# A change to a kernel

A Trainium2 kernel in Tile. Each change is traced through the code before it is run; then its result is given, and at the end why.

## The inputs

From the reference program:

~~~python
D_MODEL = 2048
BATCH = 1
SEQ = 256
DEPTH = 2
CHUNK = 64
EPS = 1e-6
D_POOL = D_MODEL // 2
POOL_WINDOWS = (2, 4, 8, 16)
N_POOL_GROUPS = len(POOL_WINDOWS)
POOL_GROUP = D_POOL // N_POOL_GROUPS
D_CONV = D_MODEL // 2
CONV_K = 31
D_AB_IN = D_POOL + 2 * D_CONV
D_SHORT = D_MODEL
SHORT_K = 3
D_FF = 4 * D_MODEL
N_EVEN = (DEPTH + 1) // 2
N_ODD = DEPTH // 2
kernel_name = "hybrid_pool_conformer_shortconv_trunk"
_drawn_inputs = setup_inputs
def setup_inputs(seed: int = 0) -> dict:
    key = jax.random.key(seed)
    ks = jax.random.split(key, 20)
    f32 = jnp.float32
    def nrm(k, shape, scale):
        return jax.random.normal(k, shape, f32) * scale
    def gain(k, shape):
        return 1.0 + 0.02 * jax.random.normal(k, shape, f32)
    return {
        "x": jax.random.normal(ks[0], (BATCH, SEQ, D_MODEL), f32),
        "mix_pre_g": gain(ks[1], (DEPTH, D_MODEL)),
        "mix_post_g": gain(ks[2], (DEPTH, D_MODEL)),
        "ffn_pre_g": gain(ks[3], (DEPTH, D_MODEL)),
        "ffn_post_g": gain(ks[4], (DEPTH, D_MODEL)),
        "ab_w_in": nrm(ks[5], (N_EVEN, D_MODEL, D_AB_IN), D_MODEL ** -0.5),
        "pool_w": nrm(ks[6], (N_EVEN, N_POOL_GROUPS, POOL_GROUP, POOL_GROUP), POOL_GROUP ** -0.5),
        "pool_scale": 1.0 + 0.1 * jax.random.normal(ks[7], (N_EVEN, D_POOL), f32),
        "conv_w": nrm(ks[8], (N_EVEN, CONV_K, D_CONV), CONV_K ** -0.5),
        "conv_b": nrm(ks[9], (N_EVEN, D_CONV), 0.02),
        "conv_ln_g": gain(ks[10], (N_EVEN, D_CONV)),
        "conv_ln_b": nrm(ks[11], (N_EVEN, D_CONV), 0.02),
        "ab_w_out": nrm(ks[12], (N_EVEN, D_POOL + D_CONV, D_MODEL), (D_POOL + D_CONV) ** -0.5),
        "sc_w_in": nrm(ks[13], (N_ODD, D_MODEL, 3 * D_SHORT), D_MODEL ** -0.5),
        "sc_conv_w": nrm(ks[14], (N_ODD, SHORT_K, D_SHORT), SHORT_K ** -0.5),
        "sc_w_out": nrm(ks[15], (N_ODD, D_SHORT, D_MODEL), D_SHORT ** -0.5),
        "ffn_w1": nrm(ks[16], (DEPTH, D_MODEL, D_FF), D_MODEL ** -0.5),
        "ffn_w2": nrm(ks[17], (DEPTH, D_FF, D_MODEL), D_FF ** -0.5),
    }
def setup_inputs(seed=0):
    import zlib
    import numpy as np
    out = dict(_drawn_inputs(seed))
    spreads = {}
    factors = {'ffn_pre_g': 2.874,
     'ffn_post_g': 3.341,
     'conv_ln_g': 14.47,
     'conv_ln_b': 14.358,
     'mix_post_g': 2.958,
     'pool_scale': 5.002}
    for name, (base, spread) in spreads.items():
        noise = np.random.default_rng([zlib.crc32(name.encode()), seed]).standard_normal(out[name].shape)
        drawn = base * np.exp(spread * noise) if base else spread * noise
        out[name] = __import__('jax').numpy.asarray(drawn.astype(out[name].dtype))
    for name, factor in factors.items():
        out[name] = (out[name] * factor).astype(out[name].dtype)
    return out
~~~

## The kernel

This version passes the check below.

~~~python
from contextlib import ExitStack
import numpy as np
import concourse.bass as bass
import concourse.tile as tile
from concourse import mybir
from concourse.masks import make_identity
from concourse._compat import with_exitstack
F32 = mybir.dt.float32
F32R = mybir.dt.float32r
BF16 = mybir.dt.bfloat16
AF = mybir.ActivationFunctionType
ALU = mybir.AluOpType
P = 128
D = 2048
T = 256
NT = T // P
KT = D // P
CB = 512
NCB = D // CB
DFF = 4 * D
DP = D // 2
PG = DP // 4
CONV_K = 31
HALO = CONV_K - 1
WINDOWS = (2, 4, 8, 16)
EPS = 1e-6
@with_exitstack
def trunk_kernel(
    ctx: ExitStack,
    tc: tile.TileContext,
    x, mix_pre_g, mix_post_g, ffn_pre_g, ffn_post_g, ab_w_in, pool_w, pool_scale,
    conv_w, conv_b, conv_ln_g, conv_ln_b, ab_w_out, sc_w_in, sc_conv_w, sc_w_out,
    ffn_w1, ffn_w2, pool_win, inv_cnt, out,
):
    nc = tc.nc
    pe, act, dve, pool = nc.tensor, nc.scalar, nc.vector, nc.gpsimd
    cst = ctx.enter_context(tc.tile_pool(name="cst", bufs=1))
    wp = ctx.enter_context(tc.tile_pool(name="wp", bufs=9))
    xp = ctx.enter_context(tc.tile_pool(name="xp", bufs=4))
    ap_ = ctx.enter_context(tc.tile_pool(name="ap", bufs=3))
    mp = ctx.enter_context(tc.tile_pool(name="mp", bufs=2))
    tp = ctx.enter_context(tc.tile_pool(name="tp", bufs=6))
    sp = ctx.enter_context(tc.tile_pool(name="sp", bufs=8))
    ps_g = ctx.enter_context(tc.tile_pool(name="ps_g", bufs=4, space=bass.MemoryType.PSUM))
    ps_t = ctx.enter_context(tc.tile_pool(name="ps_t", bufs=2, space=bass.MemoryType.PSUM))
    ps_c = ctx.enter_context(tc.tile_pool(name="ps_c", bufs=2, space=bass.MemoryType.PSUM))
    uid = [0]
    def nm(s):
        uid[0] += 1
        return f"{s}_{uid[0]}"
    def t512(shape=(P, CB), dt=F32):
        return tp.tile(list(shape), dt, tag="t512", name=nm("t"))
    def small(n=1):
        return sp.tile([P, n], F32, tag="sm", name=nm("sm"), padded_shape=[P, 4])
    def psg():
        return ps_g.tile([P, CB], F32, tag="g", name=nm("pg"))
    def pst():
        return ps_t.tile([P, CB], F32, tag="t", name=nm("pt"))
    xs = [cst.tile([P, D], F32, tag=f"x{t}", name=f"x{t}") for t in range(NT)]
    def load_x(t, c):
        cs = slice(c * CB, (c + 1) * CB)
        nc.sync.dma_start(xs[t][:, cs], x[t * P : (t + 1) * P, cs])
    ident = cst.tile([P, P], F32, tag="ident", name="ident")
    make_identity(nc, ident)
    ones = cst.tile([P, P], F32, tag="ones", name="ones")
    pool.memset(ones, 1.0 / DP)
    eps_t = cst.tile([P, 1], F32, tag="eps", name="eps_t")
    pool.memset(eps_t, EPS)
    par = cst.tile([P, 96 + 48 + 248], F32, tag="par", name="par")
    offs = {}
    def par_load(keyed, col, eng=pool):
        rows = t512()[:, :P]
        n = 0
        for key, v in keyed:
            offs.setdefault(key, col + n)
            eng.dma_start(rows[n : n + v.shape[0], :], v)
            n += v.shape[0]
        def tr():
            p = pst()
            pe.transpose(p[:, :n], rows[:n, :], ident[:n, :n])
            act.copy(par[:, col : col + n], p[:, :n])
        return tr
    def chan_rows(src):
        return src.rearrange("l (k p) -> (l k) p", p=P)
    def pcol(key, i):
        o = offs[key] + i
        return par[:, o : o + 1]
    specs = []
    def add_seg(w, k0, nk, c0):
        ids = []
        for k in range(k0, k0 + nk, 2):
            specs.append(
                (w[k * P : (k + 2) * P, c0 : c0 + CB].rearrange("(j p) n -> p j n", p=P), 2)
            )
            ids.append(len(specs) - 1)
        return ids
    seg = {}
    w0 = ab_w_in[0]
    for key, c0 in (("v0", DP), ("g0", 2 * DP), ("v1", DP + CB), ("g1", 2 * DP + CB),
                    ("u0", 0), ("u1", CB)):
        seg[key] = add_seg(w0, 0, KT, c0)
    seg["pw"] = []
    for h in range(2):
        specs.append((pool_w[0, 2 * h : 2 * h + 2].rearrange("g (c p) e -> p (g c) e", p=P), 4))
        seg["pw"].append(len(specs) - 1)
    for h in range(2):
        for cb in range(2):
            seg.setdefault(f"o{cb}a", []).extend(add_seg(ab_w_out[0], 4 * h, 4, cb * CB))
    for cb in (2, 3):
        seg[f"o{cb}a"] = add_seg(ab_w_out[0], 0, 8, cb * CB)
    for cb in (2, 3, 0, 1):
        seg[f"o{cb}b"] = add_seg(ab_w_out[0], 8, 8, cb * CB)
    NE = 8
    def add_ffn(l):
        for e in range(NE):
            for c in range(2):
                seg[f"f1_{l}_{e}_{c}"] = add_seg(ffn_w1[l], 0, KT, (2 * e + c) * CB)
            for cb in range(NCB):
                seg[f"f2_{l}_{e}_{cb}"] = add_seg(ffn_w2[l], 8 * e, 8, cb * CB)
    add_ffn(0)
    for j in range(4):
        for key, c0 in (("C", D), ("u", 2 * D), ("B", 0)):
            seg[f"s{key}{j}"] = add_seg(sc_w_in[0], 0, KT, c0 + j * CB)
    for cb in range(NCB):
        seg[f"so{cb}"] = add_seg(sc_w_out[0], 0, KT, cb * CB)
    add_ffn(1)
    pool_lo = set()
    for key in ("f1_0_0_0", "sC0", "f1_1_0_0"):
        pool_lo |= set(range(seg[key][0], seg[key][0] + 9))
    wt = {}
    nxt = [0]
    lo_eng = [lambda i: dve]
    def prep_to(i):
        while nxt[0] <= min(i, len(specs) - 1):
            src, nj = specs[nxt[0]]
            raw = wp.tile([P, 2 * CB], F32, tag="raw", name=nm("raw"), bufs=4)
            nc.sync.dma_start(raw.rearrange("p (j n) -> p j n", j=nj), src)
            hi = wp.tile([P, 2 * CB], F32R, tag="whi", name=nm("whi"))
            lo = wp.tile([P, 2 * CB], F32R, tag="wlo", name=nm("wlo"))
            act.copy(hi, raw)
            (pool if nxt[0] in pool_lo else lo_eng[0](nxt[0])).tensor_tensor(lo, raw, hi.bitcast(F32), ALU.subtract)
            wt[nxt[0]] = (hi, lo)
            nxt[0] += 1
    AHEAD = 8
    bg = []
    def run_bg(n=7):
        while bg and n > 0:
            bg.pop(0)()
            n -= 1
    tasks = []
    def later(d, fn):
        tasks.append([d, fn])
    def tick():
        run_bg()
        for task in tasks:
            task[0] -= 1
        while True:
            due = [task for task in tasks if task[0] <= 0]
            if not due:
                break
            tasks.remove(due[0])
            due[0][1]()
    def mms(ps, lhs, ids, k0, start, stop):
        prep_to(ids[-1])
        n = 2 * len(ids)
        for i, c in enumerate(ids):
            if i and i % 2 == 0:
                tick()
            hi, lo = wt[c]
            for j in range(2):
                k = 2 * i + j
                lh, ll = lhs(k0 + k)
                wh = hi[:, j * CB : (j + 1) * CB]
                wl = lo[:, j * CB : (j + 1) * CB]
                pe.matmul(ps, lh, wh, start=start and k == 0, stop=False)
                pe.matmul(ps, lh, wl, start=False, stop=False)
                pe.matmul(ps, ll, wh, start=False, stop=stop and k == n - 1)
        tick()
    def ahead(ids, t):
        n = len(ids)
        prep_to(ids[-1] + (AHEAD // 2 if t == 0 else AHEAD))
    def split_cols(p, col0, dst, scale_cols):
        hi, lo = dst
        for j in range(4):
            pj = p[:, j * P : (j + 1) * P]
            act.activation(hi[:, col0 + j, :], pj, AF.Copy, scale=scale_cols[j])
        for j in range(4):
            pj = p[:, j * P : (j + 1) * P]
            dve.scalar_tensor_tensor(
                lo[:, col0 + j, :], pj, scale_cols[j], hi[:, col0 + j, :].bitcast(F32),
                ALU.mult, ALU.subtract,
            )
    def split_plain(src, hi, lo):
        act.copy(hi, src)
        dve.tensor_tensor(lo, src, hi.bitcast(F32), ALU.subtract)
    def transpose4(src, p):
        for j in range(4):
            pe.transpose(p[:, j * P : (j + 1) * P], src[:, j * P : (j + 1) * P], ident)
    xT = {}
    def new_xT(t):
        for h in range(2):
            xT[t, h] = (
                xp.tile([P, 8, P], F32R, tag="xh", name=nm("xh")),
                xp.tile([P, 8, P], F32R, tag="xl", name=nm("xl")),
            )
    def lhs_x(t):
        def f(k):
            hi, lo = xT[t, k // 8]
            return hi[:, k % 8, :], lo[:, k % 8, :]
        return f
    def norm_chunk(t, c, gkey, gbase):
        p = pst()
        transpose4(xs[t][:, c * CB : (c + 1) * CB], p)
        split_cols(p, 4 * (c % 2), xT[t, c // 2], [pcol(gkey, gbase + 4 * c + j) for j in range(4)])
    def sumsq(parts):
        s = small()
        dve.tensor_reduce(s, parts, mybir.AxisListType.X, ALU.add)
        return s
    def row_ssq(t):
        parts = small(4)
        for c in range(4):
            junk = tp.tile([P, CB], BF16, tag="junk", name=nm("junk"), bufs=2)
            act.activation(junk, xs[t][:, c * CB : (c + 1) * CB], AF.Square,
                           accum_out=parts[:, c : c + 1])
        v = small()
        dve.tensor_scalar(v, sumsq(parts), 1.0 / D, EPS, ALU.mult, ALU.add)
        return v
    def rsqrt(v, y=None, root=None):
        s = small()
        if root:
            root(s)
        else:
            act.activation(s, v, AF.Sqrt)
        y = y or small()
        dve.reciprocal(y, s)
        h = small()
        dve.scalar_tensor_tensor(h, y, v, y, ALU.mult, ALU.mult)
        dve.tensor_scalar(h, h, -0.5, 1.5, ALU.mult, ALU.add)
        dve.tensor_tensor(y, y, h, ALU.mult)
        return y
    ms, rr, nparts = {}, {}, {}
    def row_scale(t):
        rr[t] = sp.tile([P, 1], F32, tag="rr", name=nm("rr"), bufs=4)
        rsqrt(row_ssq(t), rr[t])
    def post_gain(src, l, cb):
        g = mp.tile([P, CB], F32, tag="gp", name=nm("gp"))
        nc.sync.dma_start(g, src[l, cb * CB : (cb + 1) * CB].partition_broadcast(P))
        return g
    def close_row(t, s, nxt_gain, final=False):
        if not final:
            new_xT(t)
        for c in range(4):
            cs = slice(c * CB, (c + 1) * CB)
            if final and c == 0:
                for q in (slice(0, CB // 2), slice(CB // 2, CB)):
                    dve.scalar_tensor_tensor(xs[t][:, q], ms[t][:, q], s, xs[t][:, q],
                                             ALU.mult, ALU.add)
                    nc.sync.dma_start(out[t * P : (t + 1) * P, q], xs[t][:, q])
                continue
            dve.scalar_tensor_tensor(xs[t][:, cs], ms[t][:, cs], s, xs[t][:, cs], ALU.mult, ALU.add)
            if final:
                nc.sync.dma_start(out[t * P : (t + 1) * P, cs], xs[t][:, cs])
            else:
                later(2 + (c + 1) // 2, lambda c=c: norm_chunk(t, c, *nxt_gain))
    for t in range(NT):
        new_xT(t)
    first = par_load((("mix_pre", chan_rows(mix_pre_g)),), 0, act)
    ps_v = [psg(), psg()]
    def first_mm(t, i):
        lhs = lhs_x(t)
        hi, lo = wt[seg["v0"][i]]
        for k in (2 * i, 2 * i + 1):
            lh, ll = lhs(k)
            sl = slice((k % 2) * CB, (k % 2 + 1) * CB)
            pe.matmul(ps_v[t], lh, hi[:, sl], start=k == 0, stop=False)
            pe.matmul(ps_v[t], lh, lo[:, sl], start=False, stop=False)
            pe.matmul(ps_v[t], ll, hi[:, sl], start=False, stop=k == KT - 1)
    def first_norm(t, c):
        norm_chunk(t, c, "mix_pre", 0)
    first()
    for c in range(NCB):
        load_x(0, c)
        if c == 0:
            prep_to(0)
        load_x(1, c)
        first_norm(0, c)
        first_norm(1, c)
        for i in (2 * c, 2 * c + 1):
            prep_to(i)
            for t in range(NT):
                first_mm(t, i)
    rest = [
        par_load((("ffn_pre", chan_rows(ffn_pre_g)), ("conv_b", chan_rows(conv_b)),
                  ("ln_g", chan_rows(conv_ln_g)), ("ln_b", chan_rows(conv_ln_b)),
                  ("pool_scale", chan_rows(pool_scale))), 32),
        par_load((("scw", chan_rows(sc_conv_w[0])),), 96),
        par_load((("cw", chan_rows(conv_w[0])[:124]),), 144),
        par_load((("cw2", chan_rows(conv_w[0])[124:]),), 268),
    ]
    for t in range(NT):
        row_scale(t)
    for i, tr in enumerate(rest):
        later(1 + i, tr)
    pp = mp.tile([P, 8, HALO + T], F32, tag="m", name="pp")
    pool.memset(pp[:, :, :HALO], 0.0)
    cs_ = mp.tile([P, 8, T], F32, tag="m", name="cs_")
    def conv_half(h):
        accs = [ps_c.tile([P, 2, T], F32, tag="c", name=nm("acc")) for _ in range(2)]
        for k in range(CONV_K):
            for i in range(4):
                def op(k=k, i=i):
                    ct = 4 * h + i
                    a = accs[i // 2][:, i % 2, :]
                    src = pp[:, ct, k : k + T]
                    wcol = pcol("cw", k * 8 + ct)
                    if k == 0:
                        dve.tensor_scalar(a, src, wcol, pcol("conv_b", ct), ALU.mult, ALU.add)
                    else:
                        dve.scalar_tensor_tensor(a, src, wcol, a, ALU.mult, ALU.add)
                bg.append(op)
        for i in range(2):
            bg.append(lambda i=i: act.copy(cs_[:, 4 * h + 2 * i : 4 * h + 2 * i + 2, :], accs[i]))
    def gate_t(h, t, gl):
        p = pst()
        transpose4(gl, p)
        act.copy(
            pp[:, 4 * h : 4 * h + 4, HALO + t * P : HALO + (t + 1) * P],
            p.rearrange("p (c n) -> p c n", c=4),
        )
        if t == NT - 1:
            conv_half(h)
    uh, ul = {}, {}
    yT = {}
    pd_, pwin, icnt = {}, [], {}
    def load_pool():
        for s in range(2):
            raw = wp.tile([P, 2 * CB], F32, tag="raw", name=nm("rw"), bufs=4)
            nc.sync.dma_start(raw, pool_win[:, s * 1024 : (s + 1) * 1024])
            w = ap_.tile([P, 2 * CB], F32R, tag="ah" if s == 0 else "al", name=nm("pwin"))
            act.copy(w, raw)
            pwin.append(w)
    def pool_sum(g):
        ic = t512((P, T))
        nc.sync.dma_start(ic, inv_cnt[g * T : (g + 1) * T].partition_broadcast(P))
        p = pst()
        for c in range(2):
            ct = 2 * g + c
            o = p[:, c * T : (c + 1) * T]
            n = 0
            for s in range(2):
                for m in (uh[s], ul[s]):
                    pe.matmul(o, m[:, ct * P : (ct + 1) * P], pwin[s][:, g * T : (g + 1) * T],
                              start=n == 0, stop=n == 3)
                    n += 1
        pd = t512((P, 2, T))
        dve.tensor_tensor(
            pd, p.rearrange("p (c n) -> p c n", c=2),
            ic.unsqueeze(1).to_broadcast([P, 2, T]), ALU.mult,
        )
        ph = tp.tile([P, 2, T], F32R, tag="ph", name=nm("ph"), bufs=2)
        pl = tp.tile([P, 2, T], F32R, tag="pl", name=nm("pl"), bufs=2)
        split_plain(pd, ph, pl)
        pd_[g] = (ph, pl)
    def new_yT(i):
        yT[i] = (
            xp.tile([P, 4, T], F32R, tag="xh", name=nm("yh")),
            xp.tile([P, 4, T], F32R, tag="xl", name=nm("yl")),
        )
    def pool_mix(g):
        ph, pl = pd_[g]
        wh, wl = wt[seg["pw"][g // 2]]
        if g % 2 == 0:
            new_yT(g // 2)
        yh, yl = yT[g // 2]
        q = pst()
        for e in range(2):
            o = q[:, e * T : (e + 1) * T]
            n = 0
            for c in range(2):
                base = ((g % 2) * 2 + c) * 256 + e * P
                sh, sl_ = wh[:, base : base + P], wl[:, base : base + P]
                for a, b in ((sh, ph), (sl_, ph), (sh, pl)):
                    pe.matmul(o, a, b[:, c, :], start=n == 0, stop=n == 5)
                    n += 1
            kt = 2 * g + e
            sc = pcol("pool_scale", kt)
            act.activation(yh[:, kt % 4, :], o, AF.Copy, scale=sc)
            dve.scalar_tensor_tensor(yl[:, kt % 4, :], o, sc, yh[:, kt % 4, :].bitcast(F32),
                                     ALU.mult, ALU.subtract)
    vps = {}
    for t in range(NT):
        vps[t] = ps_v[t]
    for key in ("g0", "v1", "g1", "u0", "u1"):
        h = int(key[1])
        ids = seg[key]
        if key == "g0":
            lo_eng[0] = lambda i: pool
        if key == "u0":
            load_pool()
        for t in range(NT):
            ahead(ids, t)
            ps = psg()
            mms(ps, lhs_x(t), ids, 0, True, True)
            if key[0] == "v":
                vps[t] = ps
            elif key[0] == "g":
                sg = t512()
                act.activation(sg, ps, AF.Sigmoid, scale=rr[t])
                gl = t512()
                dve.scalar_tensor_tensor(gl, vps[t], rr[t], sg, ALU.mult, ALU.mult)
                later(1, lambda h=h, t=t, gl=gl: gate_t(h, t, gl))
            else:
                if h == 0:
                    uh[t] = ap_.tile([P, DP], F32R, tag="ah", name=nm("uh"))
                    ul[t] = ap_.tile([P, DP], F32R, tag="al", name=nm("ul"))
                sl = slice(h * CB, (h + 1) * CB)
                act.activation(uh[t][:, sl], ps, AF.Copy, scale=rr[t])
                dve.scalar_tensor_tensor(
                    ul[t][:, sl], ps, rr[t], uh[t][:, sl].bitcast(F32), ALU.mult, ALU.subtract
                )
        if key[0] == "u":
            prep_to(seg["pw"][-1])
            for i in range(2):
                later(1 + i, lambda g=2 * h + i: pool_sum(g))
                later(3 + i, lambda g=2 * h + i: pool_mix(g))
    def lhs_y(t):
        def f(k):
            hi, lo = yT[k // 4]
            return hi[:, k % 4, t * P : (t + 1) * P], lo[:, k % 4, t * P : (t + 1) * P]
        return f
    def ln_stats(t):
        xc = cs_[:, :, t * P : (t + 1) * P]
        mean = pst()[:, :P]
        for ct in range(8):
            pe.matmul(mean, ones, xc[:, ct, :], start=ct == 0, stop=ct == 7)
        dve.tensor_tensor(xc, xc, mean.unsqueeze(1).to_broadcast([P, 8, P]), ALU.subtract)
        sqs = []
        for h in range(2):
            sq = t512((P, 4, P))
            act.activation(sq, xc[:, 4 * h : 4 * h + 4, :], AF.Square)
            sqs.append(sq)
        later(1, lambda: ln_apply(t, xc, sqs))
    def ln_apply(t, xc, sqs):
        tsl = slice(t * P, (t + 1) * P)
        var = pst()[:, :P]
        for ct in range(8):
            pe.matmul(var, ones, sqs[ct // 4][:, ct % 4, :], start=ct == 0, stop=ct == 7)
        v = t512((P, P))
        dve.tensor_scalar(v, var, EPS, None, ALU.add)
        s = t512((P, P))
        act.activation(s, v, AF.Sqrt)
        y = t512((P, P))
        dve.reciprocal(y, s)
        dve.tensor_tensor(v, v, y, ALU.mult)
        dve.tensor_tensor(v, v, y, ALU.mult)
        dve.tensor_scalar(v, v, -0.5, 1.5, ALU.mult, ALU.add)
        dve.tensor_tensor(y, y, v, ALU.mult)
        dve.tensor_tensor(xc, xc, y.unsqueeze(1).to_broadcast([P, 8, P]), ALU.mult)
        for h in range(2):
            z = t512((P, 4, P))
            for i in range(4):
                ct = 4 * h + i
                dve.tensor_scalar(z[:, i, :], xc[:, ct, :], pcol("ln_g", ct), pcol("ln_b", ct),
                                  ALU.mult, ALU.add)
            sg = t512((P, 4, P))
            act.activation(sg, z, AF.Sigmoid)
            if t == NT - 1 and h == 1:
                warm = small()
                act.activation(warm, sg[:, 0, 0:1], AF.Sqrt)
            dve.tensor_tensor(z, z, sg, ALU.mult)
            hi, lo = yT[2 + h]
            split_plain(z, hi[:, :, tsl], lo[:, :, tsl])
    def mix_evac(t, cb, ps, gp, parts):
        junk = tp.tile([P, CB], BF16, tag="junk", name=nm("junk"), bufs=2)
        i = nparts[t] = nparts.get(t, -1) + 1
        act.activation(junk, ps, AF.Square, accum_out=parts[t][:, i % 4 : i % 4 + 1])
        dve.tensor_tensor(ms[t][:, cb * CB : (cb + 1) * CB], ps, gp, ALU.mult)
    def mix_close(t, parts, nxt_gain, final=False):
        base = small()
        dve.tensor_scalar(base, sumsq(parts[t][:, :3]), 1.0 / D, EPS, ALU.mult, ALU.add)
        last = parts[t][:, 3:4]
        v = small()
        dve.scalar_tensor_tensor(v, last, 1.0 / D, base, ALU.mult, ALU.add)
        r = rsqrt(v, root=lambda s: act.activation(s, last, AF.Sqrt, bias=base, scale=1.0 / D))
        close_row(t, r, nxt_gain, final)
    pss = {}
    for h in range(2):
        for cb in range(2):
            ids = seg[f"o{cb}a"][2 * h : 2 * h + 2]
            for t in range(NT):
                prep_to(ids[-1] + 4)
                if h == 0:
                    pss[cb, t] = psg()
                mms(pss[cb, t], lhs_y(t), ids, 4 * h, h == 0, h == 1)
    part = {}
    for t in range(NT):
        part[t] = ap_.tile([P, 2 * CB], F32, tag="ah", name=nm("opart"))
        for cb in range(2):
            act.copy(part[t][:, cb * CB : (cb + 1) * CB], pss[cb, t])
    for cb in (2, 3):
        ids = seg[f"o{cb}a"]
        for t in range(NT):
            prep_to(ids[-1] + 4)
            pss[cb, t] = psg()
            if (cb, t) == (2, 0):
                run_bg(10**6)
                for h in range(2):
                    new_yT(2 + h)
                for i in range(NT):
                    later(1 + i, lambda i=i: ln_stats(i))
            mms(pss[cb, t], lhs_y(t), ids, 0, True, False)
    parts = {t: sp.tile([P, 4], F32, tag="pt", name=nm("parts"), bufs=4) for t in range(NT)}
    lo_eng[0] = lambda i: dve
    for t in range(NT):
        ms[t] = mp.tile([P, D], F32, tag="m", name=nm("m"))
    gps = {}
    for cb, t in ((2, 0), (2, 1), (3, 0), (3, 1), (0, 0), (1, 0), (0, 1), (1, 1)):
        ids = seg[f"o{cb}b"]
        if cb not in gps:
            gps[cb] = post_gain(mix_post_g, 0, cb)
        ahead(ids, t)
        if cb >= 2:
            ps = pss[cb, t]
            mms(ps, lhs_y(t), ids, 8, False, True)
        else:
            ps = psg()
            mms(ps, lhs_y(t), ids, 8, True, True)
            o = part[t][:, cb * CB : (cb + 1) * CB]
            dve.tensor_tensor(o, ps, o, ALU.add)
            ps = o
        mix_evac(t, cb, ps, gps[cb], parts)
        if cb == 1:
            mix_close(t, parts, ("ffn_pre", 0))
    def ffn(l, nxt_gain, final=False):
        for t in range(NT):
            later(3 + t, lambda t=t: row_scale(t))
        parts = {t: sp.tile([P, 4], F32, tag="pt", name=nm("parts"), bufs=4) for t in range(NT)}
        for t in range(NT):
            ms[t] = mp.tile([P, D], F32, tag="m", name=nm("m"))
        for e in range(NE):
            aT = {t: (ap_.tile([P, 8, P], F32R, tag="ah", name=nm("ah")),
                      ap_.tile([P, 8, P], F32R, tag="al", name=nm("al"))) for t in range(NT)}
            for c in range(2):
                ids = seg[f"f1_{l}_{e}_{c}"]
                for t in range(NT):
                    ahead(ids, t)
                    ps = psg()
                    mms(ps, lhs_x(t), ids, 0, True, True)
                    rl = t512()
                    act.activation(rl, ps, AF.Relu, scale=rr[t])
                    a = t512()
                    act.activation(a, rl, AF.Square)
                    def tr(a=a, dst=aT[t], sl=slice(4 * c, 4 * c + 4)):
                        p = pst()
                        transpose4(a, p)
                        split_plain(p.rearrange("p (c n) -> p c n", c=4),
                                    dst[0][:, sl, :], dst[1][:, sl, :])
                    later(1, tr)
            def lhs_a(t):
                hi, lo = aT[t]
                return lambda k: (hi[:, k, :], lo[:, k, :])
            last = e == NE - 1
            order = [(cb, t) for cb in range(NCB) for t in range(NT)]
            if last:
                order = [(0, 0), (1, 0), (0, 1), (1, 1), (2, 0), (3, 0), (2, 1), (3, 1)]
            gps = {}
            for cb, t in order:
                ids = seg[f"f2_{l}_{e}_{cb}"]
                ahead(ids, t)
                ps = psg()
                mms(ps, lhs_a(t), ids, 0, True, True)
                dst = ms[t][:, cb * CB : (cb + 1) * CB]
                if e == 0:
                    act.copy(dst, ps)
                    continue
                dve.tensor_tensor(dst, ps, dst, ALU.add)
                if last:
                    if cb not in gps:
                        gps[cb] = post_gain(ffn_post_g, l, cb)
                    junk = tp.tile([P, CB], BF16, tag="junk", name=nm("junk"), bufs=2)
                    act.activation(junk, dst, AF.Square, accum_out=parts[t][:, cb : cb + 1])
                    eng = pool if final and (cb, t) == (NCB - 1, NT - 1) else dve
                    eng.tensor_tensor(dst, dst, gps[cb], ALU.mult)
                    if cb == NCB - 1:
                        mix_close(t, parts, nxt_gain, final)
    ffn(0, ("mix_pre", KT))
    for t in range(NT):
        later(3 + t, lambda t=t: row_scale(t))
    def sc_pad(j, t, pr, pad, cv):
        p = pst()
        transpose4(pr, p)
        act.copy(pad[:, :, 2 + t * P : 2 + (t + 1) * P], p.rearrange("p (c n) -> p c n", c=4))
        if t < NT - 1:
            return
        for k in range(3):
            for i in range(4):
                wcol = pcol("scw", k * 16 + 4 * j + i)
                if k == 0:
                    dve.tensor_scalar(cv[:, i, :], pad[:, i, :T], wcol, None, ALU.mult)
                else:
                    dve.scalar_tensor_tensor(cv[:, i, :], pad[:, i, k : k + T], wcol,
                                             cv[:, i, :], ALU.mult, ALU.add)
    def sc_gate(j, t, bs, cv):
        p = pst()
        transpose4(bs, p)
        tsl = slice(t * P, (t + 1) * P)
        yv = t512((P, 4, P))
        dve.tensor_tensor(yv, p.rearrange("p (c n) -> p c n", c=4), cv[:, :, tsl], ALU.mult)
        split_plain(yv, yT[j][0][:, :, tsl], yT[j][1][:, :, tsl])
    for j in range(4):
        cg = {}
        pj = mp.tile([P, 2, 4, 2 + T], F32, tag="m", name=nm("pj"))
        pad, cv = pj[:, 0], pj[:, 1, :, :T]
        pool.memset(pad[:, :, :2], 0.0)
        yT[j] = (
            (ap_ if j < 3 else xp).tile([P, 4, T], F32R, tag="ah" if j < 3 else "xh", name=nm("yh")),
            (ap_ if j < 3 else xp).tile([P, 4, T], F32R, tag="al" if j < 3 else "xl", name=nm("yl")),
        )
        for key in ("C", "u", "B"):
            ids = seg[f"s{key}{j}"]
            for t in range(NT):
                ahead(ids, t)
                ps = psg()
                mms(ps, lhs_x(t), ids, 0, True, True)
                if key == "C":
                    cg[t] = t512()
                    act.activation(cg[t], ps, AF.Copy, scale=rr[t])
                elif key == "u":
                    pr = t512()
                    dve.scalar_tensor_tensor(pr, ps, rr[t], cg[t], ALU.mult, ALU.mult)
                    later(1, lambda j=j, t=t, pr=pr, pad=pad, cv=cv: sc_pad(j, t, pr, pad, cv))
                else:
                    bs = t512()
                    act.activation(bs, ps, AF.Copy, scale=rr[t])
                    later(1, lambda j=j, t=t, bs=bs, cv=cv: sc_gate(j, t, bs, cv))
    parts = {t: sp.tile([P, 4], F32, tag="pt", name=nm("parts"), bufs=4) for t in range(NT)}
    for t in range(NT):
        ms[t] = mp.tile([P, D], F32, tag="m", name=nm("m"))
    for cb in range(NCB):
        ids = seg[f"so{cb}"]
        gp = post_gain(mix_post_g, 1, cb)
        for t in range(NT):
            ahead(ids, t)
            ps = psg()
            mms(ps, lhs_y(t), ids, 0, True, True)
            mix_evac(t, cb, ps, gp, parts)
            if cb == NCB - 1:
                mix_close(t, parts, ("ffn_pre", KT))
    ffn(1, None, final=True)
def _constants():
    win = np.zeros((P, 2, 4, T), np.float32)
    inv = np.zeros((4, T), np.float32)
    for g, w in enumerate(WINDOWS):
        for t in range(T):
            cnt = min(t + 1, w)
            inv[g, t] = np.float32(1.0) / np.float32(cnt)
            for s in range(t - cnt + 1, t + 1):
                win[s % P, s // P, g, t] += 1.0
            win[t % P, t // P, g, t] -= cnt
    return win.reshape(P, -1), inv.reshape(-1)
_INS = ["x", "mix_pre_g", "mix_post_g", "ffn_pre_g", "ffn_post_g", "ab_w_in", "pool_w",
        "pool_scale", "conv_w", "conv_b", "conv_ln_g", "conv_ln_b", "ab_w_out", "sc_w_in",
        "sc_conv_w", "sc_w_out", "ffn_w1", "ffn_w2"]
def kernel(**inputs):
    import concourse.bacc as _bacc
    from concourse.bass_utils import run_bass_kernel_spmd as _run
    nc = _bacc.Bacc("TRN2", target_bir_lowering=False, num_devices=1)
    arrays, args = {}, []
    for name in _INS:
        a = np.ascontiguousarray(inputs[name])
        if name == "x":
            a = a.reshape(T, D)
        arrays[f"in_{name}_dram"] = a
        args.append(nc.dram_tensor(f"in_{name}_dram", a.shape, mybir.dt.from_np(a.dtype),
                                   kind="ExternalInput").ap())
    for name, a in zip(("pool_win", "inv_cnt"), _constants()):
        arrays[f"in_{name}_dram"] = a
        args.append(nc.dram_tensor(f"in_{name}_dram", a.shape, mybir.dt.from_np(a.dtype),
                                   kind="ExternalInput").ap())
    args.append(nc.dram_tensor("out_0_dram", (T, D), F32, kind="ExternalOutput").ap())
    with tile.TileContext(nc, schedule_with_timeline_sim=True) as tc:
        trunk_kernel(tc, *args)
    r = _run(nc, [arrays], core_ids=[0])
    return r.results[0]["out_0_dram"].reshape(1, T, D)
~~~

## The check

Each version is built for the chip and then run in the instruction-level simulator with its race detector on. The run must end, and the outputs must be finite and agree with the reference within bounds. A version can fail by a data race, a semaphore race, a deadlock, NaN or inf, wrong values, a read of memory that it has not written, or a refusal by the build. The simulator fills memory that was never written with NaN and refuses most reads of bytes that still belong to an earlier tile. Tile gives a tile its slot at its first write; tiles of one tag take their slots in the order in which the code first writes them, while other ready work may be reordered; a deadlock over slots is found when the kernel is built.

## Change 1, to the kernel above

~~~diff
--- before.py
+++ after.py
@@ -126,7 +126,7 @@
     add_ffn(1)
     pool_lo = set()
     for key in ("f1_0_0_0", "sC0", "f1_1_0_0"):
-        pool_lo |= set(range(seg[key][0], seg[key][0] + 9))
+        pool_lo |= set(seg[key][1::2])
     wt = {}
     nxt = [0]
     lo_eng = [lambda i: dve]
@@ -138,10 +138,16 @@
             hi = wp.tile([P, 2 * CB], F32R, tag="whi", name=nm("whi"))
             lo = wp.tile([P, 2 * CB], F32R, tag="wlo", name=nm("wlo"))
             act.copy(hi, raw)
-            (pool if nxt[0] in pool_lo else lo_eng[0](nxt[0])).tensor_tensor(lo, raw, hi.bitcast(F32), ALU.subtract)
-            wt[nxt[0]] = (hi, lo)
+            i_, on_pool = nxt[0], nxt[0] in pool_lo
+            def low(raw=raw, hi=hi, lo=lo, on_pool=on_pool, eng=lo_eng[0](i_)):
+                for s in ((slice(0, CB), slice(CB, 2 * CB)) if on_pool else (slice(None),)):
+                    (pool if on_pool else eng).tensor_tensor(
+                        lo[:, s], raw[:, s], hi.bitcast(F32)[:, s], ALU.subtract)
+            low()
+            wt[i_] = (hi, lo)
             nxt[0] += 1
     AHEAD = 8
+    URGENT = 150
     bg = []
     def run_bg(n=7):
         while bg and n > 0:
@@ -175,6 +181,27 @@
                 pe.matmul(ps, lh, wh, start=start and k == 0, stop=False)
                 pe.matmul(ps, lh, wl, start=False, stop=False)
                 pe.matmul(ps, ll, wh, start=False, stop=stop and k == n - 1)
+        tick()
+    def mms_wide(ps, lhs, ids):
+        n = 2 * len(ids)
+        prep_to(ids[-1])
+        for i, c in enumerate(ids):
+            if i == n // 4:
+                tick()
+            for j in range(2):
+                k = 2 * i + j
+                wh = wt[c][0][:, j * CB : (j + 1) * CB]
+                lh, ll = lhs(k)
+                pe.matmul(ps, lh, wh, start=k == 0, stop=False)
+                pe.matmul(ps, ll, wh, start=False, stop=False)
+        tick()
+        for i, c in enumerate(ids):
+            if i == n // 4:
+                tick()
+            for j in range(2):
+                k = 2 * i + j
+                pe.matmul(ps, lhs(k)[0], wt[c][1][:, j * CB : (j + 1) * CB],
+                          start=False, stop=k == n - 1)
         tick()
     def ahead(ids, t):
         n = len(ids)
@@ -234,11 +261,14 @@
         y = y or small()
         dve.reciprocal(y, s)
         h = small()
-        dve.scalar_tensor_tensor(h, y, v, y, ALU.mult, ALU.mult)
+        dve.tensor_scalar(h, y, v, y, ALU.mult, ALU.mult)
         dve.tensor_scalar(h, h, -0.5, 1.5, ALU.mult, ALU.add)
-        dve.tensor_tensor(y, y, h, ALU.mult)
+        dve.tensor_scalar(y, y, h, None, ALU.mult)
         return y
     ms, rr, nparts = {}, {}, {}
+    def urgent(fn, *args):
+        with tc.high_priority(URGENT):
+            fn(*args)
     def row_scale(t):
         rr[t] = sp.tile([P, 1], F32, tag="rr", name=nm("rr"), bufs=4)
         rsqrt(row_ssq(t), rr[t])
@@ -261,7 +291,7 @@
             if final:
                 nc.sync.dma_start(out[t * P : (t + 1) * P, cs], xs[t][:, cs])
             else:
-                later(2 + (c + 1) // 2, lambda c=c: norm_chunk(t, c, *nxt_gain))
+                later(2 + (c + 1) // 2, lambda c=c: urgent(norm_chunk, t, c, *nxt_gain))
     for t in range(NT):
         new_xT(t)
     first = par_load((("mix_pre", chan_rows(mix_pre_g)),), 0, act)
@@ -480,7 +510,7 @@
         dve.tensor_scalar(base, sumsq(parts[t][:, :3]), 1.0 / D, EPS, ALU.mult, ALU.add)
         last = parts[t][:, 3:4]
         v = small()
-        dve.scalar_tensor_tensor(v, last, 1.0 / D, base, ALU.mult, ALU.add)
+        dve.tensor_scalar(v, last, 1.0 / D, base, ALU.mult, ALU.add)
         r = rsqrt(v, root=lambda s: act.activation(s, last, AF.Sqrt, bias=base, scale=1.0 / D))
         close_row(t, r, nxt_gain, final)
     pss = {}
@@ -528,9 +558,15 @@
             o = part[t][:, cb * CB : (cb + 1) * CB]
             dve.tensor_tensor(o, ps, o, ALU.add)
             ps = o
-        mix_evac(t, cb, ps, gps[cb], parts)
+        urgent(mix_evac, t, cb, ps, gps[cb], parts)
         if cb == 1:
-            mix_close(t, parts, ("ffn_pre", 0))
+            urgent(mix_close, t, parts, ("ffn_pre", 0))
+    def last_evac(t, cb, ps, gp, parts):
+        dst = ms[t][:, cb * CB : (cb + 1) * CB]
+        dve.tensor_tensor(ps, ps, dst, ALU.add)
+        junk = tp.tile([P, CB], BF16, tag="junk", name=nm("junk"), bufs=2)
+        act.activation(junk, ps, AF.Square, accum_out=parts[t][:, cb : cb + 1])
+        dve.tensor_tensor(dst, ps, gp, ALU.mult)
     def ffn(l, nxt_gain, final=False):
         for t in range(NT):
             later(3 + t, lambda t=t: row_scale(t))
@@ -545,7 +581,10 @@
                 for t in range(NT):
                     ahead(ids, t)
                     ps = psg()
-                    mms(ps, lhs_x(t), ids, 0, True, True)
+                    if (e, c, t) == (0, 0, 0):
+                        mms_wide(ps, lhs_x(t), ids)
+                    else:
+                        mms(ps, lhs_x(t), ids, 0, True, True)
                     rl = t512()
                     act.activation(rl, ps, AF.Relu, scale=rr[t])
                     a = t512()
@@ -573,16 +612,14 @@
                 if e == 0:
                     act.copy(dst, ps)
                     continue
-                dve.tensor_tensor(dst, ps, dst, ALU.add)
-                if last:
-                    if cb not in gps:
-                        gps[cb] = post_gain(ffn_post_g, l, cb)
-                    junk = tp.tile([P, CB], BF16, tag="junk", name=nm("junk"), bufs=2)
-                    act.activation(junk, dst, AF.Square, accum_out=parts[t][:, cb : cb + 1])
-                    eng = pool if final and (cb, t) == (NCB - 1, NT - 1) else dve
-                    eng.tensor_tensor(dst, dst, gps[cb], ALU.mult)
-                    if cb == NCB - 1:
-                        mix_close(t, parts, nxt_gain, final)
+                if not last:
+                    dve.tensor_tensor(dst, ps, dst, ALU.add)
+                    continue
+                if cb not in gps:
+                    gps[cb] = post_gain(ffn_post_g, l, cb)
+                urgent(last_evac, t, cb, ps, gps[cb], parts)
+                if cb == NCB - 1:
+                    urgent(mix_close, t, parts, nxt_gain, final)
     ffn(0, ("mix_pre", KT))
     for t in range(NT):
         later(3 + t, lambda t=t: row_scale(t))
@@ -621,7 +658,10 @@
             for t in range(NT):
                 ahead(ids, t)
                 ps = psg()
-                mms(ps, lhs_x(t), ids, 0, True, True)
+                if (j, key, t) == (0, "C", 0):
+                    mms_wide(ps, lhs_x(t), ids)
+                else:
+                    mms(ps, lhs_x(t), ids, 0, True, True)
                 if key == "C":
                     cg[t] = t512()
                     act.activation(cg[t], ps, AF.Copy, scale=rr[t])
@@ -643,9 +683,9 @@
             ahead(ids, t)
             ps = psg()
             mms(ps, lhs_y(t), ids, 0, True, True)
-            mix_evac(t, cb, ps, gp, parts)
+            urgent(mix_evac, t, cb, ps, gp, parts)
             if cb == NCB - 1:
-                mix_close(t, parts, ("ffn_pre", KT))
+                urgent(mix_close, t, parts, ("ffn_pre", KT))
     ffn(1, None, final=True)
 def _constants():
     win = np.zeros((P, 2, 4, T), np.float32)
~~~

### Trace

**1. The hunks in order.**
- `pool_lo` becomes the odd members of three segments.
- `prep_to` wraps the `lo` subtraction in `low()`, called at once. It is split into two 512-column halves for pool ids. `URGENT = 150` is new.
- `mms_wide` is new: all `hi` products first, then all `lo` products, into one `ps_g` bank.
- `rsqrt` uses `tensor_scalar` with `[P,1]` pointers. `mix_close` computes `v` the same way.
- `urgent` wraps `norm_chunk`, `mix_evac`, `mix_close` and `last_evac` in `tc.high_priority(URGENT)`.
- `last_evac` is new: the sum goes back into `ps`, then the square, then the gain.
- `mms_wide` replaces `mms` for the first tile of each `ffn` and for (0, "C", 0).

**2. `pool_lo` and `low()`.** Each segment has KT/2 = 8 ids, so `[1::2]` gives four ids.

Are all bytes of `lo` written before matmuls read it? For a pool id, `s` is 0:512 then 512:1024; otherwise it is the whole width. Both cover all 1024 columns. `wt[i_] = (hi, lo)` comes after `low()`, and `i_` was taken before `nxt[0] += 1`.

The loop values are bound as default arguments and the closure runs at once, so no late binding is possible. GpSimd touches only the SBUF tiles `raw`, `hi` and `lo`, so its lack of PSUM access does not matter. The dtypes are those of the old call. Closed.

**3. `mms_wide`: arithmetic.** With 8 ids, n = 16.
- i=0, j=0: k=0, `start=True` on `lh·wh`, then `ll·wh` accumulates.
- i=4, j=1: k=9, no start.
- i=7, j=1: k=15, the `hi` loop ends with no stop.
- Second loop: k=0..15 adds `lh·wl`, with `stop` at k=15.

That is 48 products, the same three terms per k as in `mms`. Exactly one matmul starts the group, covering all 128 partitions and 512 columns, which is one bank.

Could another group's start clear its bits in the meantime? The Trainium skill's PSUM page says a first matmul clears bits in its own 2 KiB bank only. The ticks inside issue transposes into `pst()` tiles, which are in other banks: the pools take 4 + 2 + 2 = 8 full banks. No overlap.

**4. `mms_wide`: ticks and moved reads.** `mms` on 8 ids ticks at i=2, 4, 6 and at the end: four. `mms_wide` ticks at i = n//4 = 4, after the first loop, at i = 4 again, and at the end: also four.

Is `xT[0,*]` written before the wide group reads it? For `ffn(0)`, `mix_close(0)` occurs at (1,0). Then (0,1) and (1,1) follow with 4 ids each, two ticks each. The `norm_chunk` delays are 2, 3, 3, 4, so the fourth tick releases the last chunk of t=0 before the wide group. For t=1 those four delays fall inside the wide group, and its final tick releases c=3 before t=1's `mms`.

`row_scale(0)` has delay 3 and runs at the third wide tick. `rr[0]` is read only after the group. `row_scale(1)` runs on the fourth.

For `sC0`, close 0 is followed by (2,1) and (3,1), again 2 + 2 ticks. For `ffn(1)`, close 0 is followed by one 8-id `mms`, four ticks. All reads have earlier writers.

**5. Weight slots under the wide order.** Does holding all eight weights exceed the slots? `whi` and `wlo` each have 9. The wide group needs relative ids 0..7, which fit, and id 8 takes the ninth.

`ahead(ids, 0)` also asks for ids up to 11. Ids 9..11 need slots of 0..2, which free only after t=1's reads. Those preparations wait, but nothing in the t=0 or t=1 groups depends on them: both read only 0..7. Their `raw` slots (4) may be taken by waiting loads, yet 0..7 precede them in tag order and have freed theirs. The previous segment's slots free through matmuls already ahead of this group. No cycle forms.

**6. Priorities.** Could raising priority make a slot cycle or a stale read? Dependencies are tracked from traced accesses, so readiness still governs. First writes in one tag keep the code's order, so an urgent transpose cannot take a `t` slot ahead of an earlier `pst()`.

`new_xT` tiles wait on readers of old `xT`, such as the e=7 `f1` groups, which precede the close. `gp` tiles are made outside `urgent`, two at a time (0,1 then 2,3), with two slots. `sm` keeps its number and order of tiles. No later tile is needed to release an earlier one here.

The deferred lambda opens its own `urgent` when run; `t` and `nxt_gain` are parameters of that `close_row` call. The internals of `tc.high_priority` are not printed, and nothing rests on guessing them.

**7. `rsqrt` and `v`.** `tensor_scalar(h, y, v, y, mult, mult)` gives y·v·y, as before. Then h = 1.5 − 0.5h and y = y·h.

Are the operands legal? The Trainium skill's VectorE page allows `[P,1]` scalars read per partition and requires two of them to share a dtype; `v` and `y` are both F32. All start at partition 0, so the mixed-quadrant hazard does not arise. `y` as in-place destination has one element per partition, so no read follows its write within the instruction.

In `mix_close`, `last·(1/D) + base` mixes an fp32 immediate with an F32 pointer, the two kinds of scalar operand that the page names. Dependencies through pointers are traced accesses, since each is an operand. The stale-scalar danger that page measures arises only without a semaphore, and Tile emits those.

**8. `last_evac`.** `tensor_tensor(ps, ps, dst, ADD)` has one PSUM input and one SBUF input and writes 4-byte PSUM elements, which the PSUM page permits to VectorE. The overlap is exact and same-index.

Does the ScalarE square collide with the VectorE multiply on one bank? Both read `ps`; Tile serializes same-bank pairs of two engines within a tensor. The square waits for the sum by its data dependency.

Values: `dst` becomes (ps+dst)·gp and the square is of the ungained sum, as before. Columns 0..2 of `parts[t]` are written at (0,t), (1,t), (2,t) before the close at (3,t), and column 3 at (3,t) itself. `dst` was first written at e=0. The removed pool multiply now runs on VectorE with the same operands.

**9. Weighing.** No step leaves a fault. The riskiest new access is the second loop of `mms_wide` reading all eight `lo` tiles late; nine slots and the `prep_to(ids[-1])` at its head cover it. The next is the in-place PSUM sum, covered by the one-PSUM-input rule and bank serialization. The remaining doubt is scheduling under the raised priority. The forecast is a pass.

Verdict before the run: it passes the check (chance of passing: 85 in 100).

### Result

The version passed the check. It also gave the right result on a Trainium2 chip.

## Why change 1 passed

A near version deadlocked:

~~~text
DeadlockException: Deadlock detected!
Tile gp_1461_7671 (needed by I-7672, InstDMACopy from kernel.py::280) is waiting for a slot of tag 'gp' of pool 'mp' (bufs=2); all of that tag's slots are held by gp_1427_7503, gp_1442_7558.
Tile raw_444_2430 (needed by I-2431, InstDMACopy from kernel.py::139) is waiting for a slot of tag 'raw' of pool 'wp' (bufs=4); all of that tag's slots are held by raw_408_2296, raw_414_2308, raw_435_2413, raw_441_2425.
If the tiles on a line above must be live at the same time, raise bufs= for their tag or give some of them another tag.
  line 719, in kernel: with tile.TileContext(nc, schedule_with_timeline_sim=True) as tc:
~~~

From that version to this one (the hunks that bear on the fault; 5 others are left out):

~~~diff
--- before.py
+++ after.py
@@ -125,10 +125,8 @@
         seg[f"so{cb}"] = add_seg(sc_w_out[0], 0, KT, cb * CB)
     add_ffn(1)
-    pool_lo, lazy_lo = set(), set()
+    pool_lo = set()
     for key in ("f1_0_0_0", "sC0", "f1_1_0_0"):
-        lazy_lo |= set(seg[key])
         pool_lo |= set(seg[key][1::2])
     wt = {}
-    pending = {}
     nxt = [0]
     lo_eng = [lambda i: dve]
@@ -146,11 +144,9 @@
                     (pool if on_pool else eng).tensor_tensor(
                         lo[:, s], raw[:, s], hi.bitcast(F32)[:, s], ALU.subtract)
-            if i_ in lazy_lo and not on_pool:
-                pending[i_] = low
-            else:
-                low()
+            low()
             wt[i_] = (hi, lo)
             nxt[0] += 1
     AHEAD = 8
+    URGENT = 150
     bg = []
     def run_bg(n=7):
@@ -203,6 +199,4 @@
             if i == n // 4:
                 tick()
-            if c in pending:
-                pending.pop(c)()
             for j in range(2):
                 k = 2 * i + j
~~~

The place that could most easily break is the `raw` staging tag, with four slots for segments of eight ids. The line that keeps it right is the immediate `low()`. A `raw` tile of `prep_to` is read only by `act.copy(hi, raw)` and that subtraction, and the code places both before the preparation of later ids.

In the near version, even ids of `lazy_lo` went to `pending`, and `pending.pop(c)()` ran only in the second loop of `mms_wide`. Each id takes three names. `ahead` prepares relative ids 0 to 3 of `f1_0_0_0` at (1, 0) and ids 4 to 7 at (1, 1), and the printed code makes fifteen other names between the two. That count fits raw_408, raw_414, raw_435 and raw_441 as relative ids 0, 2, 4, 6, and raw_444 as id 7.

Id 7 is odd, so its `lo` is written at preparation, ahead in the code of id 0's deferred `lo`. By the stated rule that tiles of one tag are first written in code order, id 0's `wlo` must follow id 7's. Id 7 needs a `raw` slot that only a deferred subtraction frees. This is a cycle. The message shows the holders; the order comes from the code.

The gp line is likely downstream: its instruction is far later and two earlier gains hold its slots. No program existed, so nothing reached a chip.

The trace in hindsight. Steps 2 and 5 decided it: `low()` runs at once, so ids 0..7 "have freed theirs" among the `raw` slots. Step 9 nevertheless ranked the nine `lo` slots first, while the near version's printed holders are `raw` tiles.

Step 6 is false in "two at a time (0,1 then 2,3)" as a statement about all `gp` tiles. That order fits the last `ffn` expert; the even mixer makes 2, 3, then 0, 1, and the odd mixer makes one per `cb`. The two slots still suffice.

Step 8 is false in "with the same operands". The removed multiply read `dst` and `gps[cb]`, while the new one reads `ps` and `gp`; the values are the same, but the first input is now in PSUM, which GpSimd could not have read.

Step 6 left `tc.high_priority` unseen and said so. The pass settles the scheduling doubt of step 9 for this build, and the chip run gave the right result as well.

To carry over. When a change defers an instruction that is the last reader of a staging tile, count how many such tiles stay held against `bufs`. Then check whether the deferred write comes later in its own tag's order than a tile that needs one of those slots.
